# A change to a kernel

A Trainium2 kernel in raw Bass. Each change is traced through the code before it is run; then its result is given, and at the end why.

## The inputs

From the reference program:

~~~python
D_MODEL = 1024
BATCH = 1
SEQ = 128
DEPTH = 2
DEC_BATCH = 1
DEC_SEQ = 256
PAST_LEN = 128
GRID_W = 64
EPS = 1e-6
N_MOD = 6
POOL_GROUPS = 4
POOL_WINDOWS = (2, 4, 8, 16)
POOL_DIM = D_MODEL // 2
POOL_GROUP_DIM = POOL_DIM // POOL_GROUPS
ATT_HEADS = 4
ATT_QK_DIM = 64
ATT_V_DIM = 2 * ATT_QK_DIM
ATT_QK_TOTAL = ATT_HEADS * 2 * ATT_QK_DIM
ATT_DIM = ATT_HEADS * ATT_V_DIM
ROPE_BASE = 10000.0
Q_BLOCK = 128
SSD_DIM = D_MODEL // 2
SSD_HEAD_DIM = 64
SSD_HEADS = SSD_DIM // SSD_HEAD_DIM
SSD_GROUPS = 2
SSD_STATE = 128
SSD_CONV_W = 3
SSD_CHUNK = 128
SSD_XBC_DIM = SSD_DIM + 2 * SSD_GROUPS * SSD_STATE
MIX_DIM = POOL_DIM + ATT_DIM + SSD_DIM
IN_SIZES = (POOL_DIM, ATT_QK_TOTAL, ATT_QK_TOTAL, ATT_DIM, SSD_DIM, SSD_XBC_DIM, 2 * SSD_HEADS)
IN_DIM = sum(IN_SIZES)
FFN_DIM = ((8 * D_MODEL // 3 + 127) // 128) * 128
FFN_CONV_W = 3
kernel_name = 'hybrid_flow_prefix_trunk'
~~~

The reference program's inputs, by name, type and shape:

~~~text
x_prompt: float32 [1, 128, 1024]
x_sample: float32 [1, 256, 1024]
c: float32 [1, 1024]
cache_attn_k: float32 [1, 2, 128, 4, 2, 64]
cache_attn_v: float32 [1, 2, 128, 4, 128]
state_ssd: float32 [1, 2, 2, 8, 64, 128]
c_ctx: float32 [1024]
w_mod: float32 [2, 1024, 6144]
b_mod: float32 [2, 6144]
norm1_g: float32 [2, 1024]
w_in: float32 [2, 1024, 3600]
pool_w: float32 [2, 4, 128, 128]
pool_scale: float32 [2, 512]
att_lambda: float32 [2, 4, 64]
att_subln_g: float32 [2, 128]
ssd_conv_w: float32 [2, 3, 1024]
ssd_conv_b: float32 [2, 1024]
ssd_dt_bias: float32 [2, 2, 8]
ssd_A_log: float32 [2, 2, 8]
ssd_D: float32 [2, 8]
ssd_norm_g: float32 [2, 512]
w_gate: float32 [2, 1024, 3072]
b_gate: float32 [2, 3072]
w_branch: float32 [2, 1536, 1024]
w_out: float32 [2, 1024, 1024]
norm2_g: float32 [2, 1024]
ffn_w_up: float32 [2, 1024, 5632]
ffn_conv_w: float32 [2, 3, 5632]
ffn_conv_b: float32 [2, 5632]
ffn_w_down: float32 [2, 2816, 1024]
final_norm_g: float32 [1024]
~~~

## The kernel

This version passes the check below. Parts that the changes do not touch are left out, as marked.

~~~python
from contextlib import ExitStack
import numpy as np
import concourse.bass as bass
from concourse import mybir
F32 = mybir.dt.float32
F32R = mybir.dt.float32r
ALU = mybir.AluOpType
ACT = mybir.ActivationFunctionType
AX = mybir.AxisListType
P = 128
D = 1024
KT = D // P
DEPTH = 2
SEQ, LAT, PAST = 128, 256, 128
# ... lines 15 to 17 left out
T = CTX0 + SEQ
SEGS = ((0, LAT), (CTX0, T))
(A0, A1), (B0, B1) = SEGS
# ... lines 21 to 31 left out
FT = FFN // P
NEG = -1e30
TINY = 1e-37
XBC, UU, QQ, KK, VV, ZZ, GATE, BRANCH, OUT, UP, DOWN = (
# ... lines 36 to 41 left out
G_OF = {g: i for i, g in enumerate(GROUPS)}
# ... lines 43 to 46 left out
UNITS = ([(XBC, j, 0) for j in range(8)] + [(UU, j, 0) for j in range(4)] + [(QQ, j, 0) for j in range(4)]
# ... lines 48 to 51 left out
NU = len(UNITS)
U_OF = {u: i for i, u in enumerate(UNITS)}
AHEAD = 3
NRAW, NMOD, NHL = 4, 2, 3
JOINT = 3
# ... lines 57 to 83 left out
BEHIND = (JOINT, UP0 + JOINT, NU + JOINT, NU + UP0 + JOINT)
def joint_place(u):
    return next((u - u0 for u0 in (0, UP0) if u0 <= u < u0 + JOINT), None)
def updates(u):
    kind, _j, part = UNITS[u]
    return kind == OUT or kind == DOWN and part == 2
def closing_unit(g):
    kind, j = GROUPS[g]
# ... lines 92 to 94 left out
def done_after(u):
    kind, j, part = UNITS[u]
# ... lines 97 to 120 left out
MOD_NO = {lu: i for i, lu in enumerate(MODS)}
# ... lines 122 to 134 left out
for _u, (_k, _j, _c) in enumerate(UNITS):
# ... lines 136 to 185 left out
def norm_number(l, nth):
    return 2 * l + nth - 1
def count(l, per, i):
    return l * per + i + 1
class Steps:
    def __init__(self, eng, sem):
        self.eng, self.sem, self.n = eng, sem, 0
# ... lines 193 to 196 left out
def tables():
# ... lines 198 to 221 left out
    for g, w in enumerate(WINDOWS):
# ... lines 223 to 231 left out
def build(nc, wstream, whead, par, bias, tab, xs, xp, cvec, cvec_rows, kc, vc, st0, fng, y, newk, newv, news):
    ctx = ExitStack()
    with ctx:
        def sb(name, shape, dt=F32, where=ctx):
            return where.enter_context(nc.sbuf_tensor(name, shape, dt))
        def sem(name):
            return ctx.enter_context(nc.semaphore(name))
# ... lines 239 to 243 left out
        hh = sb("hh", [P, KT, T], F32R)
# ... lines 245 to 349 left out
        misc = ctx.enter_context(nc.psum_tensor("misc", [P, 512], F32))
        mixes = ctx.enter_context(nc.psum_tensor("mixes", [P, 3, 512], F32))
        mix5 = mixes[:, 0, :]
        mix6 = mixes[:, 1, :]
        mix7 = mixes[:, 2, :]
        dtc = gates[:, 13, :]
        head_bank = [(mix7, mix5)[p % 2][:, 8 * (p // 2):8 * (p // 2) + 8] for p in range(KT // 2)]
        wt_bank = (acc[3], misc[:, :])
        mz = misc[:, 0:T]
        LAST = slice(3 * P, 4 * P)
        def score_banks(t):
            if t < 2:
                return mix5[:, 0:PAST + LAT], mix6[:, 0:PAST + LAT]
            return mix5[:, LAST], mix6[:, LAST]
        def weight_tiles(i, t):
            if t < 2:
                return pr[:, i % 2, 0, :], pr[:, i % 2, 1, :]
            return sqa[:, 0:P], prc[:, :]
        def turned(i):
            a0 = (PAST + LAT) * (i % 2)
            return at_[:, a0:a0 + P * (3 if i % 2 == 0 else 4)]
        def value_bank(t):
            return (mix5, mix7, mix6)[t][:, LAST]
        SUM_BANKS = (misc, mix5)
        row_banks = (rowf, rowb)
        ring = [cv[:, 0, :], cv[:, 1, :], th[:, 0, :], th[:, 1, :]]
        def prm_(name, i=0, n=1):
            at = PAR[name][0] + i
            return prm[:, at:at + n]
        wdt = prm_("wdt", 0, KT * 16).rearrange("p (k c) -> p k c", k=KT)
        def tab_(name):
            at, n = TAB[name]
            return tb[:, at:at + n]
        ident, ones, le, ge = (tab_(n) for n in ("ident", "ones", "le", "ge"))
        tri, neg = (le, ge), (tab_("negf"), tab_("negb"))
        cos, sin = tab_("cos"), tab_("sin")
        edge = tab_("edge").rearrange("p (g s k) -> p g s k", g=4, s=2)
        cs_in = sem("cs_in")
        x_in = sem("x_in")
        tab_in = sem("tab_in")
        ones_in = sem("ones_in")
        rows_made = sem("rows_made")
        part_done = sem("part_done")
        part_in = sem("part_in")
        head_in = [sem(f"head_in{j}") for j in range(KT)]
        head_done = sem("head_done")
        scale_ready = sem("scale_ready")
        affine_done = sem("affine_done")
        fg_in = sem("fg_in")
        par_in = [sem(f"par_in{l}") for l in range(DEPTH)]
        cache_in = sem("cache_in")
        state_in = sem("state_in")
        raw_in = [sem(f"raw_in{i}") for i in range(NRAW)]
        mod_in = [sem(f"mod_in{i}") for i in range(NMOD)]
        hi_done = sem("hi_done")
        hi_left = sem("hi_left")
        joint_left = sem("joint_left")
        lo_done = sem("lo_done")
        pool_lo_done = sem("pool_lo_done")
        unit_used = sem("unit_used")
        branch_half = sem("branch_half")
        mod_used = sem("mod_used")
        crow_in = sem("crow_in")
        crow_tanh = sem("crow_tanh")
        crow_ready = sem("crow_ready")
        cs_ready = sem("cs_ready")
        cs_tanh = sem("cs_tanh")
        cs_half = sem("cs_half")
        wt_done = sem("wt_done")
        wt_in = sem("wt_in")
        misc_done = sem("misc_done")
        z_ss = sem("z_ss")
        zeroed = sem("zeroed")
        sq_done = sem("sq_done")
        sq_sum = sem("sq_sum")
        sq_last = sem("sq_last")
        prescaled = sem("prescaled")
        rs_ready = sem("rs_ready")
        sum_half = sem("sum_half")
        rs_half = sem("rs_half")
# ... lines 430 to 435 stand in the diff
        cv_done = sem("cv_done")
        cv_tanh = sem("cv_tanh")
        cv_out = sem("cv_out")
        par_ready = sem("par_ready")
        lam_exp = sem("lam_exp")
        lam_sum = sem("lam_sum")
        wd_hi = sem("wd_hi")
        u_in = sem("u_in")
        pooled = sem("pooled")
        pads = sem("pads")
        op_done = sem("op_done")
        qk_in = sem("qk_in")
        qk_done = sem("qk_done")
        v_in = sem("v_in")
        z_tanh = sem("z_tanh")
        z_done = sem("z_done")
        dt_in = sem("dt_in")
        dt_raw = sem("dt_raw")
        dt_log = sem("dt_log")
        dt_floor = sem("dt_floor")
        ln_done = sem("ln_done")
        adt_done = sem("adt_done")
        ada_done = sem("ada_done")
        runs_out = sem("runs_out")
        rows_in = [sem(f"rows_in{d}") for d in range(2)]
        sm_done = sem("sm_done")
        ede_done = sem("ede_done")
        wdc_done = sem("wdc_done")
        s_done = sem("s_done")
        nm_done = sem("nm_done")
        exp_done = sem("exp_done")
        a_done = sem("a_done")
        tr_done = sem("tr_done")
        at_done = sem("at_done")
        av_done = sem("av_done")
        o_done = sem("o_done")
        rooted = sem("rooted")
        ot_done = sem("ot_done")
        ors_done = sem("ors_done")
        on_done = sem("on_done")
        xt_done = sem("xt_done")
        xt_in = sem("xt_in")
        xw_done = sem("xw_done")
        cst_done = sem("cst_done")
        st_done = sem("st_done")
        xk_done = sem("xk_done")
        xwe_done = sem("xwe_done")
        ends_done = sem("ends_done")
        ends_kept = sem("ends_kept")
        d_done = sem("d_done")
        e_done = sem("e_done")
        eb_done = sem("eb_done")
        m_done = sem("m_done")
        y_done = sem("y_done")
        yz_done = sem("yz_done")
        zsq_done = sem("zsq_done")
        zsq_sum = sem("zsq_sum")
        zrs_done = sem("zrs_done")
        zn_done = sem("zn_done")
        g_done = sem("g_done")
        gb_done = sem("gb_done")
        mg_done = sem("mg_done")
        k_out = sem("k_out")
        v_out = sem("v_out")
        st_out = sem("st_out")
        y_scaled = sem("y_scaled")
        y_ready = sem("y_ready")
        y_out = sem("y_out")
        dve_step = sem("dve_step")
        act_step = sem("act_step")
        pool_step = sem("pool_step")
        SP_N1, SP_OP, SP_OT, SP_Z, SP_MG, SP_N2, SP_FF = 0, 8, 12, 16, 20, 28, 36
        NSPLIT = SP_FF + FT
        F_N1, F_MG, F_N2, F_FF = 0, 8, 16, 24
        NFULL = F_FF + FT
        def raw_slot(u):
            return u % NRAW
        def raw_value(l, u):
            return 16 * (l * (NU // NRAW) + u // NRAW + 1)
        def wait_lo(eng, n):
# ... lines 516 to 540 left out
        def _(sp):
# ... lines 542 to 551 left out
            for i, (l, kind, u) in enumerate(STREAM):
                if i == JOINT:
# ... lines 554 to 556 left out
                if i == JOINT + 1:
# ... lines 558 to 568 left out
            for i, (j0, j1) in enumerate(Y_PARTS):
# ... lines 570 to 573 left out
        def _(pool):
# ... lines 575 to 603 left out
            def pooling(l, j):
# ... lines 605 to 619 left out
                for (a, b), u0 in zip(SEGS, (ULAT, UCTX)):
                    n = b - a
                    step.then(nc.gpsimd.tensor_scalar(out[:, a:b], win[:, u0:u0 + n], 1.0 / WINDOWS[j], None, ALU.mult))
                    nc.gpsimd.tensor_tensor(out[:, a:a + PADL], win[:, u0:u0 + PADL], edge[:, j, 0, :], ALU.mult)
                    step.then(nc.gpsimd.tensor_tensor(out[:, b - PADL:b], win[:, u0 + n - PADL:u0 + n],
                                                      edge[:, j, 1, :], ALU.mult))
                    ins = nc.gpsimd.tensor_tensor(out[:, a:b], out[:, a:b], ut[:, j, u0:u0 + n], ALU.subtract)
# ... lines 627 to 633 left out
            def load_rows(l, y_):
# ... lines 635 to 641 left out
                for d, bank in enumerate(row_banks):
# ... lines 643 to 647 left out
            for l in range(DEPTH):
# ... lines 649 to 654 left out
                for u in range(NU):
# ... lines 656 to 701 left out
                    if u >= DOWN0 and UNITS[u][2] == 2:
                        if u == DOWN0 + 2:
                            pool.wait_ge(misc_done, count(l, NMISC, M_N2))
                        sum_square(UNITS[u][1], norm_number(l + 1, 0))
# ... lines 706 to 709 left out
        def _(pe):
            mm = nc.tensor.matmul
            def mean_squares(l, i):
                n = norm_number(l, i == M_N2)
                misc_turn(l, i)
                pe.wait_ge(sq_sum, POOLED_SQ * (n + 1))
                for (a0, a1), bank in zip(SEGS, SUM_BANKS):
                    mm(bank[:, a0:a1], ones, sqa[:, a0:a1], start=True, stop=False)
                pe.wait_ge(sq_done, KT + (KT - 1) * (n + 1))
                for (a0, a1), bank in zip(SEGS, SUM_BANKS):
                    mm(bank[:, a0:a1], ones, th[:, (KT - 2) % 2, a0:a1], start=False, stop=False)
                pe.wait_ge(sq_last, 2 * n + 1)
                mm(mz[:, A0:A1], ones, th[:, (KT - 1) % 2, A0:A1], start=False, stop=True).then_inc(sum_half, 1)
                pe.wait_ge(sq_last, 2 * n + 2)
                mm(mix5[:, B0:B1], ones, th[:, (KT - 1) % 2, B0:B1], start=False, stop=True).then_inc(misc_done, 1)
            def fill_gap():
                for _ in range(GAP_PRODUCTS):
                    mm(mix6[:, 0:T], ident, tb[:, 0:T], start=True, stop=True)
            def conditioning_rows():
                for v in range(2):
                    for k in range(KT):
                        last = mm(acc[2 * v + k // 4][:, P * (k % 4):P * (k % 4) + P],
# ... lines 732 to 746 left out
            def shift_products(j):
# ... lines 748 to 751 left out
                for k in range(KT):
                    g = k % 4
                    last = mm(mix6[32 * g:32 * g + 32, P * i:P * i + P], cpad[:, k, :], head[:, 2 * j, P * k:P * k + P],
                              start=(k < 4), stop=(k >= 4))
                return last
            def scale_products(j):
                p = j // 2
                n, at = PE_SCALE.index(j), P * head_slots(p).index(KT + j)
                for k in range(KT):
# ... lines 761 to 763 left out
                    last = mm(mix6[32 * g:32 * g + 32, at:at + P], cpad[:, k, :], wt[:, n % NWT, k, :],
                              start=(k < 4), stop=(k >= 4))
                return last
            def head_sums(p):
                pe.wait_ge(part_in, p + 1)
                for i in range(len(head_slots(p))):
                    last = mm(head_bank[p][:, 2 * i:2 * i + 2], part[:, P * i:P * i + P], tab_("sel")[:, 0:2],
                              start=True, stop=True)
                last.then_inc(head_done, 1)
            def first_joint():
                def weights(i, k):
                    return wh[:, i, P * k:P * k + P], wl[:, i, P * k:P * k + P]
                def high_products(k, i):
                    w1, w2 = weights(i, k)
                    mm(acc[i][:, 0:T], w1, hh[:, k, :], start=(k == 0), stop=False)
                    mm(acc[i][:, 0:T], w2, hh[:, k, :], start=False, stop=False)
                def low_product(k, i):
                    return mm(acc[i][:, 0:T], weights(i, k)[0], hl[:, k, :], start=False, stop=(k == KT - 1))
                def tile(k, between=None):
                    if k == 0:
                        for i in range(JOINT):
                            wait_lo(pe, i)
                    pe.wait_ge(h_hi, count(0, NSPLIT, SP_N1 + k))
                    for i in range(JOINT):
# ... lines 788 to 790 left out
                    pe.wait_ge(h_lo, count(0, NSPLIT, SP_N1 + k))
                    for i in range(JOINT):
# ... lines 793 to 811 left out
                pe.wait_ge(h_hi, count(0, NSPLIT, SP_N1 + k - 1))
                high_products(k - 1, 0)
                pe.wait_ge(h_lo, count(0, NSPLIT, SP_N1 + k - 1))
                low_product(k - 1, 0)
                pe.wait_ge(h_hi, count(0, NSPLIT, SP_N1 + k))
                high_products(k, 0)
                pe.wait_ge(h_lo, count(0, NSPLIT, SP_N1 + k))
                low_product(k, 0).then_inc(unit_used, 1)
                for i in range(1, JOINT):
                    high_products(k - 1, i)
                    low_product(k - 1, i)
                    high_products(k, i)
                    low_product(k, i).then_inc(unit_used, 1)
            def first_squares():
                for j in range(KT):
                    pe.wait_ge(sq_done, j + 1)
                    last = mm(mz, ones, sq0[:, j, :], start=(j == 0), stop=(j == KT - 1))
                last.then_inc(misc_done, 1)
            def misc_turn(l, i):
                if i:
                    misc_read(pe, l, i - 1)
                elif l:
                    misc_read(pe, l - 1, NMISC - 1)
            def three(out, sh, sl, mhi, mlo, start, stop):
                mm(out, sh, mhi, start=start, stop=False)
                mm(out, sh, mlo, start=False, stop=False)
                return mm(out, sl, mhi, start=False, stop=stop)
            def unit(l, u):
                kind, j, part = UNITS[u]
                s = (l * NU + u) % NHL
                wait_lo(pe, l * NU + u)
                def blk(b):
                    return wh[:, s, P * b:P * b + P], wl[:, s, P * b:P * b + P]
                def open_bank(g):
                    if g >= BANKS:
                        group_read(pe, l, g - BANKS)
                    return acc[g % BANKS]
                if kind == VV:
                    for c in range(NCH):
                        g = G_OF[(VV, c)]
                        bank = acc[g % BANKS] if part else open_bank(g)
                        tok = slice(CHUNK0[c], CHUNK0[c] + P)
                        for kk in range(2):
                            k = 2 * part + kk
                            wsl = slice(4 * P * kk, 4 * P * kk + 4 * P)
                            last = three(bank[:, :], hh[:, k, tok], hl[:, k, tok], wh[:, s, wsl], wl[:, s, wsl],
                                         k == 0, k == KT - 1)
                elif kind == BRANCH:
                    b = j // KT
                    src = ((hh, hl, 0), (hh, hl, 4), (osh, osl, 0))[b]
                    for jj in range(2):
                        g = G_OF[(BRANCH, j + jj)]
                        bank = open_bank(g)
                        for k in range(4):
                            if jj == 0 and j % KT == 0:
                                pe.wait_ge(h_lo, count(l, NSPLIT, (SP_OP, SP_OT, SP_Z)[b] + k))
                            w1, w2 = blk(4 * jj + k)
                            last = three(bank[:, 0:T], w1, w2, src[0][:, src[2] + k, :], src[1][:, src[2] + k, :],
                                         k == 0, k == 3)
                        if jj == 0:
                            last.then_inc(branch_half, 1)
                elif kind == DOWN:
                    g = G_OF[(DOWN, j)]
                    k0, k1 = DOWN_CUTS[part]
                    bank = open_bank(g) if part == 0 else acc[g % BANKS]
                    for k in range(k0, k1):
                        if j == 0:
                            pe.wait_ge(h_lo, count(l, NSPLIT, SP_FF + k))
                        w1, w2 = blk(k - k0)
                        last = three(bank[:, 0:T], w1, w2, ah[:, k, :], al[:, k, :], k == 0, k == FT - 1)
                else:
                    g = G_OF[(kind, j)]
                    bank = open_bank(g)
                    first = SP_MG if (kind, j) == (OUT, 0) else None
                    srch, srcl = (mh, ml) if kind == OUT else (hh, hl)
                    late = (KT - 2, KT - 1) if first is not None else ()
                    for k in range(KT - len(late)):
                        if first is not None:
                            pe.wait_ge(h_lo, count(l, NSPLIT, first + k))
                        w1, w2 = blk(k)
                        last = three(bank[:, 0:T], w1, w2, srch[:, k, :], srcl[:, k, :], k == 0, k == KT - 1)
                    for k in late:
                        pe.wait_ge(h_hi, count(l, NSPLIT, first + k))
                        w1, w2 = blk(k)
                        mm(bank[:, 0:T], w1, srch[:, k, :], start=False, stop=False)
                        mm(bank[:, 0:T], w2, srch[:, k, :], start=False, stop=False)
                    for k in late:
                        pe.wait_ge(h_lo, count(l, NSPLIT, first + k))
# ... lines 900 to 906 stand in the diff
                    g = G_OF[(kind, i)]
                    if g >= BANKS:
                        group_read(pe, l, g - BANKS)
                    banks.append(acc[g % BANKS])
                def weights(i, k):
                    s = (l * NU + u0 + i) % NHL
                    return wh[:, s, P * k:P * k + P], wl[:, s, P * k:P * k + P]
# ... lines 914 to 925 stand in the diff
                        if i == 0 and k == KT - 3:
                            last.then_inc(joint_left, 1)
                pe.wait_ge(h_lo, count(l, NSPLIT, split0 + KT - 2))
                product(0, KT - 2)
                pe.wait_ge(h_hi, count(l, NSPLIT, split0 + KT - 1))
                w1, w2 = weights(0, KT - 1)
                mm(banks[0][:, 0:T], w1, hh[:, KT - 1, :], start=False, stop=False)
                mm(banks[0][:, 0:T], w2, hh[:, KT - 1, :], start=False, stop=False)
                pe.wait_ge(h_lo, count(l, NSPLIT, split0 + KT - 1))
                mm(banks[0][:, 0:T], w1, hl[:, KT - 1, :], start=False, stop=True).then_inc(unit_used, 1)
                for i in range(1, JOINT):
                    product(i, KT - 2)
                    product(i, KT - 1).then_inc(unit_used, 1)
            def time_steps(l):
                misc_turn(l, M_DT)
                pe.wait_ge(par_ready, l + 1)
                for half, src in enumerate((hh, hl)):
                    for k in range(KT):
                        g = 32 * (k % 4)
                        last = mm(mz[g:g + 32, :], wd[:, k, :], src[:, k, :].bitcast(F32),
                                  start=(half == 0 and k < 4), stop=(half == 1 and k >= 4))
                last.then_inc(misc_done, 1)
            def time_transposes(l):
                misc_turn(l, M_DTT)
                for c in range(NCH):
                    last = mm(mz[:, 16 * c:16 * c + 16], dtc[:, CHUNK0[c]:CHUNK0[c] + P], tab_("sel"),
                              start=True, stop=True)
                last.then_inc(misc_done, 1)
            def cumulative(l):
                misc_turn(l, M_SM)
                pe.wait_ge(adt_done, l + 1)
                a3 = adt[:, :].rearrange("p (c h) -> p c h", c=NCH)
                n = NCH * SSD_H
                for d in range(2):
                    mm(mz[:, n * d:n * d + n], tri[d], a3[:, :, SSD_H * d:SSD_H * d + SSD_H], start=True, stop=True)
                mm(mz[:, 2 * n:4 * n], ones, adt[:, :], start=True, stop=True)
                pe.wait_ge(ada_done, l + 1)
                for c in range(NCH):
                    for d in range(2):
                        last = mm(mz[32 * c:32 * c + 32, 2 * P:3 * P], ada[:, c, d, :], tri[d], start=(d == 0), stop=(d == 1))
                last.then_inc(misc_done, 1)
            def scores(l, i):
                h, chunks = TASKS[i]
                if i % 2 == 0:
                    pe.wait_ge(qk_done, count(l, 2 * HEADS, 2 * h + 1))
                if i == 0:
                    pe.wait_ge(cache_in, 32 * (l + 1))
                if i:
                    pe.wait_ge(exp_done, count(l, HEADS * NCH, last_part(i - 1)))
                if i and i % 2 == 0:
                    pe.wait_ge(o_done, count(l, NATT, i - 2))
                for t in chunks:
                    nk, k0 = (PAST + LAT, 0) if t < 2 else (SEQ, PAST + CTX0)
                    for m_, out in enumerate(score_banks(t)):
                        q = slice(QK * m_, QK * m_ + QK)
                        for n in range(2):
                            half = slice(HALF * n, HALF * n + HALF)
                            tok = slice(CHUNK0[t] + HALF * n, CHUNK0[t] + HALF * n + HALF)
                            last = mm(out[half, :], qt[q, h, tok], kt_[q, h, k0:k0 + nk], start=True, stop=True)
                last.then_inc(s_done, 1)
            def transposes(l, i):
                pe.wait_ge(a_done, count(l, NATT, i))
                if i:
                    pe.wait_ge(at_done, count(l, NATT, i - 1))
                elif l == 0:
                    pe.wait_ge(scale_ready, KT // 2)
                for b in range(3):
                    last = nc.tensor.transpose(mix7[:, P * b:P * b + P], pr[:, i % 2, 0, P * b:P * b + P], ident)
                if i % 2:
                    last = nc.tensor.transpose(mix7[:, LAST], weight_tiles(i, 2)[0], ident)
                last.then_inc(tr_done, 1)
            def values(l, i):
                if i == 0:
                    pe.wait_ge(v_in, count(l, NCH, NCH - 1))
                pe.wait_ge(at_done, count(l, NATT, i))
                if i % 2 == 0 or i == NATT - 1:
                    pe.wait_ge(exp_done, count(l, HEADS * NCH, last_part(min(i + 1, NATT - 1))))
                if i:
                    pe.wait_ge(o_done, count(l, NATT, i - 1))
                for n, t in VALUES[i]:
                    h = TASKS[n][0]
                    tiles = (0, 1, 2) if t < 2 else (3,)
                    for b, v in enumerate(tiles):
                        last = mm(value_bank(t), turned(n)[:, P * v:P * v + P], vv[:, v, P * h:P * h + P],
                                  start=(b == 0), stop=(b == len(tiles) - 1))
                last.then_inc(av_done, 1)
            def chunk(l, c):
# ... lines 1013 to 1022 left out
                for g in range(2):
                    last = mm(mix6[:, P * (2 + g):P * (3 + g)], xbc[:, 4 + g, tok], xbc[:, 6 + g, tok],
                              start=True, stop=True)
                last.then_inc(xt_done, 1)
            def chunk_state(l, k):
# ... lines 1028 to 1033 left out
                for g in range(2):
                    last = mm(mix7[:, 2 * P * g:2 * P * g + 2 * P], bg[:, c, P * g:P * g + P],
                              xw[:, 2 * P * g:2 * P * g + 2 * P], start=True, stop=True)
                last.then_inc(cst_done, 1)
            def end_states(l):
                pe.wait_ge(xwe_done, 2 * (l + 1))
                for d, bank in enumerate((mix6, mix7)):
                    for g in range(2):
                        last = mm(bank[:, 2 * P * g:2 * P * g + 2 * P], bge[:, P * g:P * g + P],
                                  xwe[:, d, 2 * P * g:2 * P * g + 2 * P], start=True, stop=True)
                    last.then_inc(ends_done, 1)
            def scan_out(l, y_):
# ... lines 1046 to 1061 left out
                for i0 in (0, 2):
                    for n in range(nt):
                        for i in (i0, i0 + 1):
                            out = mix7[64 * (i % 2):64 * (i % 2) + 64, P * (i // 2):P * (i // 2) + P]
                            s_, m_ = term(i, n)
                            last = mm(out, s_, m_, start=(n == 0), stop=(n == nt - 1))
                last.then_inc(y_done, 1)
            def mixers(l, s):
# ... lines 1070 to 1081 left out
                if SLOT_PW <= s < SLOT_PW + 4:
# ... lines 1083 to 1085 left out
                    mm(mz, prm_("plw", P * j, P), gates[:, 16 + j, :], start=True, stop=True).then_inc(misc_done, 1)
# ... lines 1087 to 1090 left out
                if SLOT_A <= s < SLOT_A + 2:
# ... lines 1092 to 1096 left out
                    for i, bank in enumerate((mix5, mix6)):
# ... lines 1098 to 1105 left out
                if s == SLOT_RMS + 1:
                    misc_turn(l, M_SSD)
                    pe.wait_ge(xt_in, count(l, NCH, NCH - 1))
                    for g, bank in enumerate(SUM_BANKS):
                        pe.wait_ge(zsq_sum, 2 * l + g + 1)
                        mm(bank[:, 0:T], ones, rst[:, 2 * g, :], start=True, stop=True).then_inc(misc_done, 1)
# ... lines 1112 to 1136 left out
        def _(act):
# ... lines 1138 to 1153 left out
            def inv_rms(l, i, n):
# ... lines 1155 to 1161 left out
                else:
                    act.wait_ge(h_full, count(l - 1, NFULL, F_N2 + KT - 1))
                act.wait_ge(sum_half, norm_number(l, i == M_N2) + 1)
                step.then(af(rs[:, A0:A1], mz[:, A0:A1], ACT.Ln, bias=eps, scale=1.0 / n))
                af(rs[:, A0:A1], rs[:, A0:A1], ACT.Exp, scale=-0.5).then_inc(rs_half, 1)
                act.wait_ge(misc_done, count(l, NMISC, i))
                step.then(af(rs[:, B0:B1], mix5[:, B0:B1], ACT.Ln, bias=eps, scale=1.0 / n))
                af(rs[:, B0:B1], rs[:, B0:B1], ACT.Exp, scale=-0.5).then_inc(rs_ready, 1)
            def high(l, full, dst, src):
                if full is not None:
                    act.wait_ge(h_full, count(l, NFULL, full))
                af(dst, src, ACT.Copy).then_inc(h_hi, 1)
            def ahead(l, u):
                n = l * NU + u + AHEAD
                if n < DEPTH * NU:
                    hi(n // NU, n % NU)
            def affine(b, scale, shift0, j):
                for v, (a0, a1) in enumerate(SEGS):
                    last = af(b[:, a0:a1], b[:, a0:a1], ACT.Identity, bias=mod[:, shift0 + j, v:v + 1],
                              scale=scale[:, j, v:v + 1])
                step.then(last)
            def transposed(j):
                n = PE_SCALE.index(j)
                if n >= NWT:
                    act.wait_ge(part_done, PE_SCALE[n - NWT] // 2 + 1)
                for half in range(2):
                    act.wait_ge(wt_done, 2 * n + half + 1)
                    af(wt[:, n % NWT, 4 * half:4 * half + 4, :].rearrange("p k c -> p (k c)"), wt_bank[half],
                       ACT.Copy).then_inc(wt_in, 1)
            def head_part(p):
                act.wait_ge(part_done, p + 1)
                if p:
                    act.wait_ge(head_done, p)
                n = P * len(head_slots(p))
                af(part[:, 0:n], mix6[:, 0:n], ACT.Copy).then_inc(part_in, 1)
            def first_high(j):
                b = ring[j % 4]
                if j in DVE_AFFINE:
                    act.wait_ge(affine_done, DVE_AFFINE.index(j) + 1)
                else:
                    act.wait_ge(h_full, F_N1 + j + 1)
                    act.wait_ge(scale_ready, j // 2 + 1)
                    affine(b, sc1, 0, j)
                high(0, None, hh[:, j, :], b)
            def first_norm():
                transposed(2)
                first_high(0)
                head_part(1)
                first_high(1)
                transposed(4)
                first_high(2)
                head_part(2)
                first_high(3)
                first_high(4)
                first_high(5)
                transposed(6)
                head_part(3)
                first_high(6)
                first_high(7)
            def prescale(l, nth):
                scale = sc2 if nth else sc1
                act.wait_ge(scale_ready, KT // 2 + 2 * l + nth)
                if nth:
                    act.wait_ge(h_lo, count(l, NSPLIT, SP_MG + KT - 1))
                else:
                    act.wait_ge(h_lo, count(l - 1, NSPLIT, NSPLIT - 1))
                for j in range(2):
                    for v, (a0, a1) in enumerate(SEGS):
                        last = af(ring[j][:, a0:a1], x[:, j, a0:a1], ACT.Identity, scale=scale[:, j, v:v + 1])
                    last.then_inc(prescaled, 1)
            def norm(l, nth):
                scale, shift0 = (sc2, 3 * KT) if nth else (sc1, 0)
                for j in range(KT):
                    b = ring[j % 4]
                    if j == 0:
                        act.wait_ge(full_half, norm_number(l, nth) + 1)
                    else:
                        act.wait_ge(h_full, count(l, NFULL, (F_N2 if nth else F_N1) + j))
                    if j < 2:
                        for v, (a0, a1) in enumerate(SEGS):
# ... lines 1242 to 1247 stand in the diff
                        high(l, None, hh[:, j, :], b)
                act.preload_act_table_set(TANH_EXP)
            def params(l):
                act.wait_ge(par_in[l], 16)
                if l:
                    act.wait_ge(wdc_done, l)
                af(eal[:, :], prm_("alog", 0, 16), ACT.Exp)
                af(wd[:, :, 0:16], wdt, ACT.Copy).then_inc(wd_hi, 1)
                act.wait_ge(lam_sum, l + 1)
                af(lams[:, 2:4], lams[:, 0:2], ACT.Exp).then_inc(lam_exp, 1)
            def row_tanh(n, rows, junk):
                act.wait_ge(crow_in, 16 * n)
                for v in range(2):
                    af(junk[:, v, :], rows[:, v, :], ACT.Tanh, scale=0.5).then_inc(crow_tanh, 1)
            def square(n, j):
                act.wait_ge(x_new, KT * n + j + 1)
                if j >= 2:
                    act.wait_ge(sq_sum, POOLED_SQ * n + j - 1)
                af(th[:, j % 2, :], x[:, j, :], ACT.Square).then_inc(sq_done, 1)
            def evac(l, g):
                kind, j = GROUPS[g]
                bank = acc[g % BANKS]
                group_done(act, l, g)
                if kind in (XBC, UP):
                    n = j if kind == XBC else 8 + j
                    w, b = ("cw", "cb") if kind == XBC else ("fw", "fb")
                    b_ = j % 2
                    tile = j if kind == XBC else (j // 2 + FT * (j % 2))
                    if kind == XBC and j < 2 or kind == UP and j < 2:
                        act.wait_ge(h_lo, count(l, NSPLIT, (SP_N1 if kind == XBC else SP_N2) + KT - 1))
                    elif kind == UP and b_ == 1:
                        act.wait_ge(h_lo, count(l, NSPLIT, SP_FF + j // 2 - 1))
                    else:
                        act.wait_ge(cv_out, count(l, 8 + FT, j - 2 if kind == XBC else 8 + j // 2 - 1))
                    af(cv[:, b_, :], bank[:, 0:T], ACT.Identity, bias=prm_(b, tile), scale=prm_(w, 3 * tile + 1)) \
                        .then_inc(cv_init, 1)
                elif kind == UU:
                    act.wait_ge(pads, l + 1)
                    af(ut[:, j, ULAT:ULAT + LAT], bank[:, 0:LAT], ACT.Copy)
                    af(ut[:, j, UCTX:UCTX + SEQ], bank[:, CTX0:T], ACT.Copy).then_inc(u_in, 1)
                elif kind in (QQ, KK):
                    dst = qt[:, j, :] if kind == QQ else kt_[:, j, PAST:PAST + T]
                    af(dst, bank[:, 0:T], ACT.Copy).then_inc(qk_in, 1)
                elif kind == VV:
                    af(vv[:, 1 + j, :], bank[:, :], ACT.Copy).then_inc(v_in, 1)
                elif kind == ZZ:
                    if j < 2:
                        act.wait_ge(cv_out, count(l, 8 + FT, 7))
                    else:
                        act.wait_ge(z_done, count(l, 4, j - 2))
                    af(th[:, j % 2, :], bank[:, 0:T], ACT.Tanh, scale=0.5).then_inc(z_tanh, 1)
                elif kind == GATE:
                    if j >= 16:
                        act.wait_ge(op_done, count(l, 4, 3))
                    if j >= LATE_TILE:
                        act.wait_ge(mod_used, MOD_NO[l, LATE[-1]] + 1)
                    af(gates[:, j, :], bank[:, 0:T], ACT.Tanh, bias=bgh[:, j:j + 1], scale=0.5).then_inc(g_done, 1)
            def conv_silu(l, g):
                kind, j = GROUPS[g]
                n = j if kind == XBC else 8 + j
                if kind == XBC or kind == UP and j % 2 == 0:
                    act.wait_ge(cv_done, count(l, NCONV, n))
                    b_ = j % 2
                    if kind == UP and j:
                        act.wait_ge(h_full, count(l, NFULL, F_FF + j // 2 - 1))
                    af(th[:, b_, :], cv[:, b_, :], ACT.Tanh).then_inc(cv_tanh, 1)
            def probabilities(l, i):
                act.wait_ge(nm_done, count(l, NATT, i))
                if i >= 2:
                    act.wait_ge(tr_done, count(l, NATT, i - 2))
                    act.wait_ge(a_done, count(l, NATT, i - 2))
                n = 0
                for t in TASKS[i][1]:
                    for out, bank in zip(weight_tiles(i, t), score_banks(t)):
                        last = af(out, bank, ACT.Exp, bias=nmb[:, i % 2, n:n + 1], scale=SCALE,
                                  accum_out=rsm[:, i % 2, n:n + 1])
                        n += 1
                    last.then_inc(exp_done, 1)
            def mixers(l, s):
                if s in TURN_AT:
# ... lines 1328 to 1334 left out
                if s in VALUE_AT:
                    i = VALUE_AT[s]
                    act.wait_ge(av_done, count(l, NATT, i))
                    for d, (n, t) in enumerate(VALUES[i]):
# ... lines 1339 to 1368 left out
                if SLOT_A <= s < SLOT_A + 2:
                    for i, bank in enumerate((mix5, mix6)):
# ... lines 1371 to 1373 left out
                if scan_task(s) is not None:
                    y_ = scan_task(s)
                    if y_ // 2 < 2:
# ... lines 1377 to 1380 left out
                        for d, bank in enumerate(row_banks):
# ... lines 1382 to 1391 left out
                if s == SLOT_RMS + 1:
                    act.preload_act_table_set(LN_EXP)
                    for g, bank in enumerate(SUM_BANKS):
# ... lines 1395 to 1407 left out
            for l in range(DEPTH):
# ... lines 1409 to 1418 left out
                for u in range(NU):
# ... lines 1420 to 1430 left out
                    if UNITS[u] in ((OUT, 4, 0), (DOWN, 4, 2)):
# ... lines 1432 to 1441 left out
                    if u == MIX0 + SLOT_SPLIT:
                        group_done(act, l, G_OF[(GATE, 23)])
                        act.wait_ge(op_done, count(l, 4, 3))
                        for i in range(4):
                            high(l, None, hh[:, i, :], ut[:, i, 0:T])
# ... lines 1447 to 1453 left out
                    if u == ENDS_KEEP:
                        act.wait_ge(h_lo, count(l, NSPLIT, SP_OP + 3))
# ... lines 1456 to 1477 left out
                    if MIX0 <= u <= MIX0 + SLOT_RMS + 1:
                        s = u - MIX0
                        mixers(l, s)
                        if s == SLOT_SPLIT + 1:
                            act.wait_ge(on_done, HEADS * (l + 1))
                            for i in range(4):
                                high(l, None, hh[:, 4 + i, :], ot[:, i, :])
# ... lines 1485 to 1494 left out
        def _(dve):
# ... lines 1496 to 1511 left out
            def low(l, i, dst, src, high_):
                dve.wait_ge(h_hi, count(l, NSPLIT, i))
# ... lines 1514 to 1518 left out
            def norm(l, nth):
                split0, shift0 = (SP_N2, 3 * KT) if nth else (SP_N1, 0)
                def full(j):
                    if j < 2:
                        dve.wait_ge(prescaled, 2 * norm_number(l, nth) + j + 1)
                        if j == 0:
                            dve.wait_ge(rs_half, norm_number(l, nth) + 1)
                            tt(ring[0][:, A0:A1], ring[0][:, A0:A1], rs[:, A0:A1], ALU.mult).then_inc(full_half, 1)
                            dve.wait_ge(rs_ready, 2 * l + nth + 1)
# ... lines 1528 to 1531 left out
                    if j >= 4:
                        dve.wait_ge(h_lo, count(l, NSPLIT, split0 + j - 4))
                    tt(ring[j % 4], x[:, j, :], rs[:, :], ALU.mult).then_inc(h_full, 1)
                def low_tile(j):
                    if j >= 2:
                        low(l, split0 + j, hl[:, j, :], ring[j % 4], hh[:, j, :])
                        return
                    dve.wait_ge(h_hi, count(l, NSPLIT, split0 + j))
                    for v, (a0, a1) in enumerate(SEGS):
                        last = stt(out=hl[:, j, a0:a1], in0=ring[j][:, a0:a1], scalar=mod[:, shift0 + j, v:v + 1],
                                   in1=hh[:, j, a0:a1].bitcast(F32), op0=ALU.add, op1=ALU.subtract)
# ... lines 1543 to 1550 left out
            def first_full(j):
                if j >= 4:
                    dve.wait_ge(h_lo, count(0, NSPLIT, SP_N1 + j - 4))
                tt(ring[j % 4], x[:, j, :], rs[:, :], ALU.mult).then_inc(h_full, 1)
            def first_affine(j):
                dve.wait_ge(h_full, F_N1 + j + 1)
                b = ring[j % 4]
                for v, (a0, a1) in enumerate(SEGS):
                    last = ts(b[:, a0:a1], b[:, a0:a1], sc1[:, j, v:v + 1], mod[:, j, v:v + 1], ALU.mult, ALU.add)
                last.then_inc(affine_done, 1)
            def first_low(j):
                low(0, SP_N1 + j, hl[:, j, :], ring[j % 4], hh[:, j, :])
# ... lines 1563 to 1604 left out
            def head_scale(p):
# ... lines 1606 to 1612 left out
                for t, tiles in ((0, [j0, j0 + 1]), (2, on_pe)):
                    if tiles:
                        a0, a1 = tiles[0], tiles[-1] + 1
                        last = tt(mod[:, a0:a1, :], bank[:, t:t + a1 - a0, :],
                                  bm[:, a0:a1].unsqueeze(2).to_broadcast([P, a1 - a0, 2]), ALU.add)
# ... lines 1618 to 1675 left out
            def branch(l, g):
# ... lines 1677 to 1686 left out
                if b == 2:
                    dve.wait_ge(gb_done, count(l, 24, j))
                    dve.wait_ge(mg_done, count(l, KT, jj))
                    if jj >= 2:
                        dve.wait_ge(h_hi, count(l, NSPLIT, SP_MG + jj - 2))
                    tt(cv[:, j % 2, :], gates[:, jj, :], gates[:, j, :], ALU.add).then_inc(h_full, 1)
                    low_merged.append(jj)
            def update(l, g):
# ... lines 1695 to 1697 left out
                for v, (a0, a1) in enumerate(SEGS):
                    gate = g1h[:, j, v:v + 1] if kind == OUT else mod[:, 5 * KT + j, v:v + 1]
                    last = stt(out=x[:, j, a0:a1], in0=acc[g % BANKS][:, a0:a1], scalar=gate, in1=x[:, j, a0:a1],
# ... lines 1701 to 1709 left out
                    tt(th[:, j % 2, a0:a1], x[:, j, a0:a1], x[:, j, a0:a1], ALU.mult).then_inc(sq_last, 1)
                if j < KT - 1:
                    last.then_inc(x_new, 1)
            def sum_square(l, j):
                n = norm_number(l, 1)
# ... lines 1715 to 1721 left out
            def softmax_max(l, i):
                dve.wait_ge(s_done, count(l, NATT, i))
                for n, t in enumerate(TASKS[i][1]):
# ... lines 1725 to 1730 left out
            def softmax_mix(l, i):
                h, chunks = TASKS[i]
                for j, t in enumerate(chunks):
# ... lines 1734 to 1767 left out
            def decays(l, y_):
# ... lines 1769 to 1772 left out
                for d, bank in enumerate(row_banks):
# ... lines 1774 to 1804 left out
            def mixers_a(l, s):
# ... lines 1806 to 1831 left out
                if s == SLOT_SPLIT:
                    for i in range(4):
                        low(l, SP_OP + i, hl[:, i, :], ut[:, i, 0:T], hh[:, i, :])
# ... lines 1835 to 1865 left out
            def mixers_b(l, s):
# ... lines 1867 to 1889 left out
                if s == SLOT_SPLIT + 1:
                    for i in range(4):
                        low(l, SP_OT + i, hl[:, 4 + i, :], ot[:, i, :], hh[:, 4 + i, :])
# ... lines 1893 to 1908 left out
            for l in range(DEPTH):
# ... lines 1910 to 1947 left out
                for u in range(NU):
# ... lines 1949 to 1971 left out
                    last_merged = UNITS[u] == (BRANCH, 3 * KT - 2, 0)
# ... lines 1973 to 2017 left out
            def weighted_tiles(j0, j1, a0, a1):
                b = yt[:, j0:j1, a0:a1]
                return tt(b, b, rs[:, a0:a1].unsqueeze(1).to_broadcast([P, j1 - j0, a1 - a0]), ALU.mult)
# ... lines 2021 to 2032 left out
def _stream(w_in, w_gate, w_branch, w_out, w_up, w_down, w_mod):
# ... lines 2034 to 2036 left out
    for what, n in [("mod", m) for m in range(MODT)] + [("w", u) for u in range(NU)]:
        if what == "mod":
            a = w_mod[:, P * n:P * n + P].T
        else:
            kind, j, part = UNITS[n]
# ... lines 2042 to 2061 left out
def kernel(**inputs):
# ... lines 2063 to 2094 left out
    for i, (l, what, u) in enumerate(STREAM):
# ... lines 2096 to 2131 left out
~~~

## The check

Each version is built for the chip and then run in the instruction-level simulator with its race detector on. The run must end, and the outputs must be finite and agree with the reference within bounds. A version can fail by a data race, a semaphore race, a deadlock, NaN or inf, wrong values, a read of memory that it has not written, or a refusal by the build. The simulator fills memory that was never written with NaN and refuses most reads of bytes that still belong to an earlier tile. The race detector takes semaphore waits and drains, with what follows from them, as order. Queue order serves between TensorE's matmuls and transposes, except in the row-tile case below; on another engine it does not order a compute instruction's write after an earlier compute instruction's read, whatever the distance. It also counts as data races, when nothing orders them, two engines on one PSUM bank and 32-partition quadrant, reads included; two matmuls from different row tiles of one tiling mode into one bank and quadrant; and two Pool instructions in which different Q7 cores both read or both write the same 16 partitions, the cores being counted from each operand's start partition. A wait on an engine's compute instruction covers its earlier compute instructions. Most reads of SBUF or PSUM bytes last written under another tensor's name are refused, padding included.

## Change 1, to the kernel above

~~~diff
--- before.py
+++ after.py
@@ -430,6 +430,7 @@
         full_half = sem("full_half")
         h_full = sem("h_full")
         h_hi = sem("h_hi")
+        first_half = sem("first_half")
         h_lo = sem("h_lo")
         x_new = sem("x_new")
         cv_init = sem("cv_init")
@@ -900,7 +901,7 @@
                         last = mm(bank[:, 0:T], blk(k)[0], srcl[:, k, :], start=False, stop=(k == KT - 1))
                 last.then_inc(unit_used, 1)
             def joint(l, u0, split0):
-                kind = UNITS[u0][0]
+                kind, nth = UNITS[u0][0], norm_number(l, u0 > 0)
                 banks = []
                 for i in range(JOINT):
                     wait_lo(pe, l * NU + u0 + i)
@@ -914,12 +915,22 @@
                 def product(i, k):
                     w1, w2 = weights(i, k)
                     return three(banks[i][:, 0:T], w1, w2, hh[:, k, :], hl[:, k, :], k == 0, k == KT - 1)
+                for v, (a0, a1) in enumerate(SEGS):
+                    if v == 0:
+                        pe.wait_ge(first_half, nth)
+                    else:
+                        pe.wait_ge(h_hi, count(l, NSPLIT, split0))
+                    for i in range(JOINT):
+                        w1, w2 = weights(i, 0)
+                        mm(banks[i][:, a0:a1], w1, hh[:, 0, a0:a1], start=(v == 0), stop=False)
+                        mm(banks[i][:, a0:a1], w2, hh[:, 0, a0:a1], start=False, stop=False)
                 for k in range(KT - 2):
-                    pe.wait_ge(h_hi, count(l, NSPLIT, split0 + k))
-                    for i in range(JOINT):
-                        w1, w2 = weights(i, k)
-                        mm(banks[i][:, 0:T], w1, hh[:, k, :], start=(k == 0), stop=False)
-                        mm(banks[i][:, 0:T], w2, hh[:, k, :], start=False, stop=False)
+                    if k:
+                        pe.wait_ge(h_hi, count(l, NSPLIT, split0 + k))
+                        for i in range(JOINT):
+                            w1, w2 = weights(i, k)
+                            mm(banks[i][:, 0:T], w1, hh[:, k, :], start=False, stop=False)
+                            mm(banks[i][:, 0:T], w2, hh[:, k, :], start=False, stop=False)
                     pe.wait_ge(h_lo, count(l, NSPLIT, split0 + k))
                     for i in range(JOINT):
                         last = mm(banks[i][:, 0:T], weights(i, k)[0], hl[:, k, :], start=False, stop=False)
@@ -1242,6 +1253,8 @@
                             if j == 0 and v:
                                 act.wait_ge(h_full, count(l, NFULL, (F_N2 if nth else F_N1) + j))
                             last = af(hh[:, j, a0:a1], b[:, a0:a1], ACT.Identity, bias=mod[:, shift0 + j, v:v + 1])
+                            if j == 0 and v == 0:
+                                last.then_inc(first_half, 1)
                         last.then_inc(h_hi, 1)
                     else:
                         affine(b, scale, shift0, j)
~~~

### Trace

1. The diff, hunk by hunk.
 - Hunk 1 adds one semaphore, `first_half`, to the `sem` list.
 - Hunk 2, in PE's `joint`, sets `nth = norm_number(l, u0 > 0)` beside `kind`.
 - Hunk 3 replaces the k = 0 high products. They become two column passes over `SEGS`, into `banks[0..2]`, reading `hh[:, 0, a0:a1]`, `wh` and `wl`. Pass v = 0 waits on `first_half`, pass v = 1 on `h_hi`. For k = 1..5 the old whole-width form stays under `if k:`, with `start=False`. The k = 0 low products still come after the `h_lo` wait.
 - Hunk 4, in ACT's `norm`, adds `last.then_inc(first_half, 1)` to the j = 0, v = 0 activation that writes `hh[:, 0, A0:A1]`.

2. Semaphore budget. The Trainium skill's overview gives 256 semaphores per NeuronCore, of which some are reserved. The printed list holds under that, even with the per-slot lists (8 for `head_in`, 4 for `raw_in`) counted out. One more does not look like a build limit, although a few declarations are not printed.

3. Accumulation flags. Do the split passes accumulate properly? Pass v = 0 writes columns 0:256 of each bank with `start=True`, then the `w2` product with `start=False` adds onto them. Pass v = 1 writes columns `B0:B1` with `start=False` on both. By the skill's PSUM page, the first matmul with the start flag clears the written bits over the whole 2 KiB bank in the quadrants it writes, and a later one overwrites where a bit is clear and adds where it is set. So in pass v = 1 the `w1` product overwrites the stale context columns and sets their bits, and the `w2` product adds. The three banks are distinct, so no start flag clears another group's bits. At k = 1, `start=False` over 0:T adds in both segments. `T = CTX0 + SEQ` and `SEGS = ((0, LAT), (CTX0, T))` cover what the consumers read. Any gap between LAT and CTX0 would matter only if CTX0 exceeds 256; the score slices use widths `PAST + LAT` and `rs` is filled on the two segments in the printed lines, which fits CTX0 = 256 and T = 384. The flags hold.

4. Bank reuse. The `start=True` write in pass v = 0 now comes earlier than the old one. Are the banks free? The lines before it still run `if g >= BANKS: group_read(pe, l, g - BANKS)` for each i, ahead of all products. `wait_lo(pe, l * NU + u0 + i)` likewise precedes the weight reads. Both closers stand before the new loop, so the weights are covered, and for the two UP joints the banks.

5. Increments of `first_half`. The only increment is in `norm(l, nth)` at j = 0, v = 0, one per call. The first norm of layer 0 runs through `first_norm` and `first_high`, which increment only `h_hi`. So the calls are (0, 1), (1, 0), (1, 1), and the semaphore goes to 1, 2, 3. The activation that writes `hh[:, 0, A0:A1]` carries the increment, so completion of the write is what it signals. ACT's side is sound.

6. The waits. `norm_number(l, nth)` returns `2 * l + nth - 1`.
 - joint for (l = 0, UP0): `u0 > 0` is True, so nth = 0 + 1 - 1 = 0, and the wait is `pe.wait_ge(first_half, 0)`. The norm in question raises it to 1.
 - joint for (l = 1, 0): 2 + 0 - 1 = 1; the producer raises it to 2.
 - joint for (l = 1, UP0): 2 + 1 - 1 = 2; the producer raises it to 3.
 Each wait is one short. The other users of the same number add one: ACT has `act.wait_ge(full_half, norm_number(l, nth) + 1)` and DVE has `dve.wait_ge(rs_half, norm_number(l, nth) + 1)`. Is the missing one made up by a different convention? Semaphores start at 0 and each norm adds one, by step 5, so a wait for 0 is met at once, and a wait for 1 is met by the previous norm's write.

7. Does something else on PE order the read after ACT's write of `hh[:, 0, 0:256]`? The chain to that write is PE's `sum_half` increment in `mean_squares`, ACT's Ln and Exp into `rs`, `rs_half`, the DVE multiply into `ring[0]`, `full_half`, then the activation into `hh`. Every link comes after PE's sum matmuls. PE's remaining gates in `joint` before the new loop are `wait_lo` (a weight split) and `group_read` of groups BANKS earlier, whose accumulators were consumed before or independently of this normalisation. `wait_lo` waits on the low part of a weight. Its helper body is left out, but the weights of the joint's own units, staged in `NHL` slots, do not on the printed lines stand after ACT's tile 0. The old code needed `pe.wait_ge(h_hi, count(l, NSPLIT, split0))` for exactly this read, and that line now guards only v = 1. For l = 0 nothing printed closes it.

8. What PE then reads. Before norm (0, 1) the block `hh[:, 0, 0:256]` holds the pooled branch's high part from `high(l, None, hh[:, i, :], ut[:, i, 0:T])`, written long before. The bytes are finite and carry the same tensor's name, so no NaN and no unwritten-memory refusal follows. PE's read is unordered with ACT's write of the same columns: either the read takes the old pooled tile, or it overlaps the write. The numbers would be wrong as well, since v = 0 would multiply stale data in the usual schedule where the normalisation takes longer. The race detector looks at order, and there is none between this read and ACT's write.

9. Remaining places. Pass v = 1 waits for `h_hi` at `count(l, NSPLIT, split0)`, which ACT raises after its second activation on tile 0; that covers columns B0:B1. The k = 0 low products stay after `h_lo`. `joint_left` at k = KT - 3 = 5 is unaffected. No new cycle is formed: the wait for 0 is met at once, and the waits for 1 and 2 are met by the previous norm's write. Increments of `first_half` come from ACT alone, in order, so no semaphore race is visible there. Operands are slices of already legal ones, with N = 256 and 128 inside one bank.

10. Weighing. The accumulation flags, banks, weights and ACT's increment all hold. The fault is the wait value `nth` in `joint`: 0, 1, 2 where 1, 2, 3 are needed, so all three joints read `hh[:, 0, 0:256]` with no order against ACT's write for that norm. The first one met is layer 0's UP joint. Wrong values would follow from the same cause, but the race should be reported first. Forecast: a data race on `hh` between PE's matmul and ACT's activation.

Verdict before the run: it fails with a data race (chance of passing: 3 in 100).

### Result

The version failed with a data race.

~~~text
RaceCondition: Single-core race (core 0)
WRITE(hh) without proper synchronization with prior op READ(hh) which is PE instruction #2101, but this WRITE is only synchronized with PE instructions through #2091.
Prior Instruction I-3577 :  PE Matmult out=[dt.float32@acc_set+512:[[2048, 128], [1, 256]]] in=[dt.float32r@hh_set:[[3072, 128], [1, 256]], dt.float32r@wl_set+2048:[[3072, 128], [1, 128]]] start_tensor_calc=False stop_tensor_calc=False tile_size=(128, 128) tile_position=(0, 0) 
Current Instruction I-10060 : ACT Activation wait:S[full_half]>=1 out=[dt.float32r@hh_set:[[3072, 128], [1, 256]]] in=[dt.float32@cv_set:[[768, 128], [1, 256]], dt.float32@mod_set+48:[[96, 128], [1, 1]], 1, 0] func=ActivationFunctionType.Identity  update:S[first_half]++1
~~~

## Trying a fix

Step 6 found this fault. The message's PE Matmult #2101 reads `hh` columns of width 256 with `wl_set`, and the write it races with is the ACT activation that does `first_half`++ after `full_half`>=1. That is layer 0's UP joint, whose wait value is 0. The repair must add one to the count.

~~~diff
--- before.py
+++ after.py
@@ -918,5 +918,5 @@
                 for v, (a0, a1) in enumerate(SEGS):
                     if v == 0:
-                        pe.wait_ge(first_half, nth)
+                        pe.wait_ge(first_half, nth + 1)
                     else:
                         pe.wait_ge(h_hi, count(l, NSPLIT, split0))
~~~

The joints now wait for 1, 2 and 3, which is what ACT's activations on columns A0:A1 of tile 0 raise `first_half` to, so each read follows its own norm's write. The accumulation flags and the bank closers held in steps 3 and 4. A new cycle is unlikely, since ACT's write needs nothing from the joint. The left-out bodies of `wait_lo` and `group_read` and the simulator's view of the split columns keep a small risk. Chance of passing: 93 in 100.

The patched version passed the check.

The pass confirms that with `nth + 1` the three joints' first reads are ordered after their own norm's write; the patched version was not run on a chip. The patch cures the fault. It keeps the split by columns and the early pass on the first segment, and gives up only the start before ACT's write, which was never valid. No other printed wait uses `first_half`, so no second place needs mending.

## Why change 1 failed

The deciding rule comes from the check: semaphore waits and drains, with what follows from them, count as order, and ACT's write of `hh[:, 0, A0:A1]` had no such order with PE's read. The wait value comes from the code. Before the change, `pe.wait_ge(h_hi, count(l, NSPLIT, split0 + k))` at k = 0 protected the read.

A chip could give wrong results: the Trainium skill's architecture page says engines synchronise only through semaphores, so PE could multiply stale columns. Not run on a chip.

The trace in hindsight. Step 6 decided it; steps 5 and 7 tied it to the activation, and they hold where the verdict rests on them. Step 5 is too narrow where it says that `first_norm` and `first_high` increment only `h_hi`: `transposed` also raises `wt_in`, `head_part` raises `part_in`, and `affine` ends in `step.then(last)`, whose body is left out. The only printed increment of `first_half` is the one that the diff adds in `norm`, so its count stands. The message also settles step 7's doubt for layer 0's UP joint: nothing in `wait_lo` or `group_read`, whose bodies are left out, orders the read there. Step 3's T = 384 and CTX0 = 256 were inferred from left-out lines; the message's 256-column access and row step of 3072 for 8 tiles agree with them. Step 8's claim of a usual schedule was a guess. Steps 3 and 4, on flags and banks, are supported in the simulator by the patched version's pass.

To carry over. When a consumer's first read is moved to a new semaphore, tabulate the increments made by the end of each producer call against each wait value. Where each item adds one and the wait is for the item with that zero-based number, the `wait_ge` value needs one added. Without it the wait asks only for the item before, and the first wait is met at once; that value is right only where the item before is what is meant, as in `act.wait_ge(head_done, p)`.
